# A change to a kernel

A Trainium2 kernel in Tile for eight cores. Each change is traced through the code before it is run; then its result is given, and at the end why.

## The inputs

From the reference program:

~~~python
D_MODEL = 2048
BATCH = 1
SEQ = 1024
DEPTH = 2
GRID_W = 64
CTX_LEN = 256
HEAD_DIM = 128
HALF_DIM = HEAD_DIM // 2
AXIS_FREQS = HEAD_DIM // 4
ROPE_THETA = 10000.0
N_HEADS_A = 8
N_KV_A = 2
N_HEADS_B = 8
N_KV_B = 2
G_A = N_HEADS_A // N_KV_A
G_B = N_HEADS_B // N_KV_B
Q_BLOCK = 128
WINDOW = 128
BAND = Q_BLOCK + 2 * WINDOW
ATTN_SCALE = HEAD_DIM ** -0.5
NEG_INF = -1e30
Q_W = (N_HEADS_A + N_HEADS_B) * HEAD_DIM
KV_A_W = N_KV_A * HEAD_DIM
KV_B_W = N_KV_B * HEAD_DIM
KV_W = 2 * KV_A_W + 2 * KV_B_W
ATTN_WIDTH = Q_W
EVEN_IN = Q_W + KV_W + ATTN_WIDTH
POOL_WIDTH = D_MODEL
POOL_SIZES = (2, 4, 8, 16)
N_POOL_GROUPS = len(POOL_SIZES)
POOL_GROUP = POOL_WIDTH // N_POOL_GROUPS
ODD_IN = 2 * POOL_WIDTH
EPS = 1e-6
N_EVEN = (DEPTH + 1) // 2
N_ODD = DEPTH // 2
kernel_name = 'hybrid_dit_gqa_window_pool_prefix'
_drawn_inputs = setup_float32
def setup_float32(seed: int = 0) -> dict:
    key = jax.random.key(0)
    ks = jax.random.split(key, 24)
    f32 = jnp.float32
    def nrm(k, shape, s):
        return jax.random.normal(k, shape, f32) * s
    return {
        'x': nrm(ks[0], (BATCH, SEQ, D_MODEL), 1.0),
        'c': nrm(ks[1], (BATCH, D_MODEL), 1.0),
        'ctx': nrm(ks[2], (BATCH, CTX_LEN, D_MODEL), 1.0),
        'c_ctx': nrm(ks[3], (D_MODEL,), 1.0),
        'ev_mod_w': nrm(ks[4], (N_EVEN, D_MODEL, 3 * D_MODEL), 0.5 * D_MODEL ** -0.5),
        'ev_mod_b': nrm(ks[5], (N_EVEN, 3 * D_MODEL), 0.02),
        'ev_pre_g': 1.0 + nrm(ks[6], (N_EVEN, D_MODEL), 0.05),
        'ev_post_g': 1.0 + nrm(ks[7], (N_EVEN, D_MODEL), 0.05),
        'ev_w_in': nrm(ks[8], (N_EVEN, D_MODEL, EVEN_IN), D_MODEL ** -0.5),
        'ev_q_norm': 1.0 + nrm(ks[9], (N_EVEN, HEAD_DIM), 0.05),
        'ev_k_norm': 1.0 + nrm(ks[10], (N_EVEN, HEAD_DIM), 0.05),
        'ev_sink': nrm(ks[11], (N_EVEN, N_HEADS_B), 0.5),
        'ev_w_out': nrm(ks[12], (N_EVEN, ATTN_WIDTH, D_MODEL), ATTN_WIDTH ** -0.5),
        'od_mod_w': nrm(ks[13], (N_ODD, D_MODEL, 3 * D_MODEL), 0.5 * D_MODEL ** -0.5),
        'od_mod_b': nrm(ks[14], (N_ODD, 3 * D_MODEL), 0.02),
        'od_pre_g': 1.0 + nrm(ks[15], (N_ODD, D_MODEL), 0.05),
        'od_post_g': 1.0 + nrm(ks[16], (N_ODD, D_MODEL), 0.05),
        'od_w_in': nrm(ks[17], (N_ODD, D_MODEL, ODD_IN), D_MODEL ** -0.5),
        'od_pool_w': nrm(ks[18], (N_ODD, N_POOL_GROUPS, POOL_GROUP, POOL_GROUP), POOL_GROUP ** -0.5),
        'od_pool_scale': 1.0 + nrm(ks[19], (N_ODD, POOL_WIDTH), 0.1),
        'od_w_out': nrm(ks[20], (N_ODD, POOL_WIDTH, D_MODEL), POOL_WIDTH ** -0.5),
    }
def setup_float32(seed=0):
    import zlib
    import numpy as np
    out = dict(_drawn_inputs(seed))
    spreads = {}
    factors = {'ev_pre_g': 3.188,
     'ev_post_g': 3.586,
     'ev_q_norm': 8.0,
     'ev_k_norm': 8.0,
     'ev_sink': 64.0,
     'od_mod_b': 2.739,
     'od_pre_g': 2.758,
     'od_post_g': 3.972}
    for name, (base, spread) in spreads.items():
        noise = np.random.default_rng([zlib.crc32(name.encode()), seed]).standard_normal(out[name].shape)
        drawn = base * np.exp(spread * noise) if base else spread * noise
        out[name] = __import__('jax').numpy.asarray(drawn.astype(out[name].dtype))
    for name, factor in factors.items():
        out[name] = (out[name] * factor).astype(out[name].dtype)
    return out
def setup_inputs():
    return {k: jnp.asarray(v).astype(jnp.bfloat16) for k, v in setup_float32(0).items()}
~~~

## The kernel

This version passes the check below. Parts that the changes do not touch are left out, as marked.

~~~python
from contextlib import ExitStack
import numpy as np
import ml_dtypes
from concourse import bass, mybir
from concourse.libnrt import (
    PhysicalAddress,
    get_dma_mask_from_physical,
    logical_to_physical_core_id,
)
F32 = mybir.dt.float32
F16 = mybir.dt.float16
BF = mybir.dt.bfloat16
ACTF = mybir.ActivationFunctionType
ALU = mybir.AluOpType
AX = mybir.AxisListType
POOL = mybir.EngineType.Pool
SP = mybir.EngineType.SP
EPS = 1e-6
SCALE = 128.0 ** -0.5
D = 2048
KT = 16
PACE = 3
PE, ACT, DVE = mybir.EngineType.PE, mybir.EngineType.Activation, mybir.EngineType.DVE
DEP = mybir.DependencyInfo(mybir.DependencyClass.Sync, mybir.DependencyReason.DATA)
def input_shard_spec():
    rows = ("core_a", "core_b")
    return {
        "x": (None, rows, None),
        "ctx": (None, rows, None),
        "ev_sink": (None, "hbm"),
        "od_pool_w": (None, "hbm", None, None),
        "od_pool_scale": (None, "hbm"),
        "od_w_out": (None, "hbm", None),
    }
# ... lines 35 to 47 left out
def _mask_consts():
    m = np.zeros((8, 128, 2, 256), np.float32)
    for pid in range(8):
        j, c = pid // 2, pid % 2
        blk = [2 * j, 2 * j + 1]
        for r in range(2):
            q = blk[r] * 128 + np.arange(128)
            outer = blk[r] + (1 if r else -1)
            for s, kb in enumerate((outer, blk[1 - r])):
                k = kb * 128 + np.arange(128)
# ... lines 58 to 71 left out
            def band(t_in):
                inside = (t_in[:, None] >= lo[None]) & (t_in[:, None] < hi[None])
                return inside / (hi - lo)[None] - (t_in[:, None] == t_out[None])
# ... lines 75 to 78 left out
def _peer(arm, r):
    src = int(arm) % 128
    dst = logical_to_physical_core_id(arm.logical - arm.logical % 8 + r, arm.node_id_4)
    pa = PhysicalAddress.from_phys(dst)
    return pa.rid, pa.pnc, get_dma_mask_from_physical(src, dst)
def _take(mask, n, taken=0):
    free = [e for e in range(16) if mask >> e & 1 and not taken >> e & 1]
    assert len(free) >= n, (mask, n, taken)
    return sum(1 << e for e in free[:n])
def kernel(tc, ins, outs):
# ... lines 89 to 100 left out
    fin = nc.dram_tensor("fin_gather", [1024, D], BF)
    g_row = nc.dram_tensor("g_row", [8, 256], F16)
    es = ExitStack()
    with es:
        order = ExitStack()
        def manual(*engines):
            order.close()
            order.enter_context(tc.manual_schedule(engines={SP, *engines}))
# ... lines 109 to 112 left out
        wk = es.enter_context(tc.sbuf_pool(name="wk", bufs=2))
        sm = es.enter_context(tc.sbuf_pool(name="sm", bufs=3))
        m1g = sb.tile([32, 256], F32, name="m1g")
        m2g = sb.tile([32, 256], F32, name="m2g")
        kvx = sb.tile([128, 2, 4, 640], F16, name="kvx")
        kx, vx = kvx[:, 0], kvx[:, 1]
        ro = [sb.tile([128, D], F16, name=f"ro{r}") for r in range(2)]
        halo = sb.tile([16, 1024], F16, name="halo")
# ... lines 121 to 127 left out
        x1 = [sb.tile([128, D], F16, name=f"x1_{r}") for r in range(2)]
        hh = sb.tile([128, 2, KT * 128], F16, name="hh")
        po = sb.tile([128, D], F16, name="po")
        gpg = sb.tile([128, D], F16, name="gpg")
        def send(dst, src, sem, rid, pnc, mask_, local=None):
            cc.remote_dma(dst, src, remote_sem=sem, pid=pnc, routing_id=rid, dma_engine_mask=mask_, local_sem=local)
        e1 = ExitStack()
        ep = e1.enter_context(tc.sbuf_pool(name="ep", bufs=1))
        hT = ep.tile([128, KT, 320], F16, name="hT")
        e2 = ExitStack()
        kp = e2.enter_context(tc.sbuf_pool(name="kp", bufs=1, reuse_waits="tile"))
        tkc, tks, tqc, tqs = (kp.tile([128, 2, 2, 128], F32, name=n) for n in ("tkc", "tks", "tqc", "tqs"))
        e0 = ExitStack()
        e0p = e0.enter_context(tc.sbuf_pool(name="e0p", bufs=1))
        def wtile(shape=(128, KT, 512)):
            return wp.tile(list(shape), BF, name="w", tag="w")
        def const(name, src, shape, dt, eng=pool):
            t = cst.tile(shape, dt, name=name)
            eng.dma_start(out=t[:], in_=src)
            return t
        xb = [sb.tile([128, D], BF, name=f"xb{r}") for r in range(2)]
        cv = cst.tile([128, 2, KT], BF, name="cv")
# ... lines 150 to 154 left out
        pg = cst.tile([40, 128], BF, name="pg")
# ... lines 156 to 159 left out
        snk = cst.tile([1, 4], BF, name="snk")
        postb = cst.tile([32, 256], BF, name="postb")
# ... lines 162 to 164 left out
        mb = cst.tile([1, 2, 3, 256], BF, name="mb")
# ... lines 166 to 180 left out
        nhalf = cst.tile([128, 8], F32, name="nhalf")
# ... lines 182 to 185 left out
        ones = cst.tile([1, 128], BF, name="ones")
        dve.memset(ones[:], 1.0)
        def rstd_of(ssq, n, width):
            ms = sm.tile([128, 8], F32, name="ms", tag="ms")
            dve.tensor_scalar(ms[:, :width], ssq, 1.0 / n, EPS, ALU.mult, ALU.add)
            rs = sm.tile([128, 8], F32, name="rs", tag="rs")
            pool.tensor_tensor(rs[:, :width], ms[:, :width], nhalf[:, :width], ALU.pow)
            return rs
        e3 = ExitStack()
        mmp = e3.enter_context(tc.psum_pool(name="mm1", bufs=5))
        tpp = e3.enter_context(tc.psum_pool(name="tp1", bufs=3))
        def mm():
            return mmp.tile([128, 512], F32, name="mm", tag="mm")
        def tp(dt=F16):
            return tpp.tile([128, 2048 // mybir.dt.size(dt)], dt, name="tp", tag="mm")
        cs = cst.tile([128, KT, 64], F16, name="cs")
        dve.memset(cs[:], 0.0)
        th = sm.tile([128, 2, KT], F32, name="th", tag="th")
        sl = sm.tile([128, 2, KT], F32, name="sl", tag="sl")
        xT = e0p.tile([128, KT, 320], F16, name="xT")
        ssx = cst.tile([128, 4], F32, name="ssx")
        dve.memset(ssx[:], 1.0)
        gm = mm()
        warm = mm()
        def heat(n):
            for _ in range(n):
                pe.matmul(warm[:], po[:, 0:128], hot, start=True, stop=True)
        def gemv(ks):
            for k in ks:
                for g in range(4):
                    v, third = g // 2, g % 2
                    pe.matmul(gm[32 * g:32 * g + 32, 0:256], cs[:, k, 32 * v:32 * v + 32], wm1[:, k, third * 256:(third + 1) * 256],
                              start=False, stop=(k == KT - 1), tile_position=(0, 32 * g))
        def flip(xh, rows, r):
            for k0 in range(0, KT, 8):
                t = tp()
                tv = t[:].rearrange("p (k r) -> p k r", k=8)
                for k in range(8):
                    pe.transpose(tv[:, k, :rows], xh[:rows, (k0 + k) * 128:(k0 + k + 1) * 128], i16[:rows, :rows])
                e = act.copy if (k0 == 0 or r == 1) else dve.tensor_copy
                e(xT[:, k0:k0 + 8, r * 128:r * 128 + rows], tv[:, :, :rows])
        def square(src, rows, cols, acc, eng):
            if eng is act:
                act.activation(x1[0][:rows, cols], src[:rows, cols], ACTF.Square, accum_out=acc)
            else:
                dve.scalar_tensor_tensor(x1[1][:rows, cols], src[:rows, cols], 1.0, src[:rows, cols], ALU.mult, ALU.mult,
                                         accum_out=acc)
# ... lines 233 to 236 left out
        for g in range(4):
            pe.matmul(gm[32 * g:32 * g + 32, 0:256], ones[0:1, 0:32], mb[0:1, 0, g % 2, :], start=True, stop=False, tile_position=(0, 32 * g))
        square(xb[0], 128, slice(0, 1024), ssx[:, 0:1], act)
        square(xb[0], 128, slice(1024, D), ssx[:, 1:2], dve)
# ... lines 241 to 248 left out
        pgT = cst.tile([128, 40], F32, name="pgT")
        dve.tensor_copy(pgT[:], pgt[:, 0:40])
        psh = cst.tile([128, 8], F32, name="psh")
# ... lines 252 to 256 left out
        m1 = wk.tile([128, 256], F32, name="m1", tag="jd", bufs=1)
        act.copy(m1[:], gm[:, 0:256])
        gate16 = cst.tile([1, 8], F16, name="gate16")
        mark = cst.tile([1, 8], F32, name="mark")
# ... lines 261 to 271 left out
        def load(dst, src, pace=PACE):
            paced.append(sp.dma_start(out=dst, in_=src))
            if len(paced) > pace:
                tc.add_manual_dep(paced[-1].ins, paced[-1 - pace].ins.name, DEP, reason="pace")
        def load_part(t, w, base, stride, hs=range(4)):
            for h in hs:
                load(t[:, h * 4:(h + 1) * 4, :],
                     w[0, :, bass.ds(cc_ * stride + base, 512)].rearrange(
                         "(k p) n -> p k n", p=128)[:, h * 4:(h + 1) * 4, :])
            return t
        def load_cols(w, base, stride):
            return load_part(wtile(), w, base, stride)
# ... lines 284 to 287 left out
        rope = wk.tile([128, 2, 2, 128], F32, name="rope", tag="jd", bufs=1)
        pool.dma_start(out=rope[:], in_=c_rope[bass.ds(ppid, 1), :, :, :, :].rearrange("o p r s n -> p (o r) s n"))
        load_part(wqa, win, 0, 512, range(1, 4))
        tc.add_manual_dep(paced[-3].ins, sent.ins.name, DEP, reason="sends first")
        cx = wk.tile([128, D], BF, name="cx", tag="jk", bufs=1)
# ... lines 293 to 301 left out
        mask = cst.tile([128, 2, 256], BF, name="mask")
        sp.dma_start(out=mask[:], in_=c_mask[bass.ds(pid, 1), :, :, :].rearrange("o p r n -> p (o r) n"))
        wza = wtile()
        load_part(wza, win, 3072, 512, range(0, 3))
        def load_rows(src):
            t = wtile((128, 4, D))
            for k in range(4):
                load(t[:, k, :], src.rearrange("(k p) n -> p k n", p=128)[:, k, :])
            return t
# ... lines 311 to 314 left out
        shT = cst.tile([128, 2, 16], F32, name="shT")
        scT = cst.tile([128, 2, 16], F32, name="scT")
# ... lines 317 to 322 left out
        def q_mm(br, r, q=None, ks=range(KT)):
            w = (wqa, wqb)[br]
            q = mm() if q is None else q
            for k in ks:
                pe.matmul(q[:], hT[:, k, r * 128:(r + 1) * 128], w[:, k, :], start=(k == 0), stop=(k == KT - 1))
            return q
        def h_row(k, r, eng):
            rows = slice(r * 128, (r + 1) * 128)
            if eng is act:
                act.activation(hT[:, k, rows], xT[:, k, rows], ACTF.Identity, scale=scT[:, 0, k:k + 1], bias=shT[:, 0, k:k + 1])
            else:
                dve.tensor_scalar(hT[:, k, rows], xT[:, k, rows], scT[:, 0, k:k + 1], shT[:, 0, k:k + 1], ALU.mult, ALU.add)
        for k in range(KT):
            h_row(k, 0, dve)
        qa = [mm() for _ in range(2)]
        q_mm(0, 0, qa[0], range(0, 8))
        flip(hh[:, 1, :], 128, 1)
        q_mm(0, 0, qa[0], range(8, KT))
        for k in range(KT):
            h_row(k, 1, dve if k % 2 else act)
        q_mm(0, 1, qa[1])
        ssc = cst.tile([64, 1], F32, name="ssc")
        square(cx, 64, slice(0, D), ssc[:], act)
        msc = cst.tile([64, 2], F32, name="msc")
# ... lines 347 to 355 left out
        dve.tensor_scalar(hh[0:64, 0, :], cx[0:64, :], msc[:, 1:2], None, ALU.mult)
        kvp = [mm() for _ in range(3)]
        def kv_mm(r, ks):
            for k in ks:
                if r < 2:
                    pe.matmul(kvp[r][:], hT[:, k, r * 128:(r + 1) * 128], wkv[:, k, :], start=(k == 0), stop=(k == KT - 1))
                    continue
                for br in range(2):
                    pe.matmul(kvp[2][64 * br:64 * br + 64, 0:256], hT[:, k, 256:320], wkv[:, k, br * 256:(br + 1) * 256],
                              start=(k == 0), stop=(k == KT - 1), tile_position=(0, 64 * br))
        for k in range(12):
            kv_mm(0, (k,))
            kv_mm(1, (k,))
            if k == 7:
                flip(hh[:, 0, :], 64, 2)
                for kk in range(KT):
                    dve.tensor_scalar(hT[:, kk, 256:320], xT[:, kk, 256:320], scT[:, 1, kk:kk + 1], shT[:, 1, kk:kk + 1], ALU.mult, ALU.add)
        e0.close()
        kw = e2.enter_context(tc.sbuf_pool(name="kw", bufs=2, reuse_waits="tile"))
# ... lines 375 to 377 left out
        qT = sb.tile([128, 2, 2, 4, 128], F16, name="qT")
        rsq = sb.tile([128, 2, 4], F32, name="rsq")
        def k_rope(r):
            kv = kvp[r]
            rk = sm.tile([128, 2], F32, name="rk", tag="rk")
            dve.memset(rk[:], 1.0)
            jk = wk.tile([128, D], BF, name="jk", tag="jk", bufs=1)
            ssq = sm.tile([128, 1], F32, name="ssq", tag="ssq")
            act.activation(jk[:, 0:128], kv[:, 0:128], ACTF.Square, accum_out=ssq[:])
            ms = sm.tile([128, 8], F32, name="ms", tag="ms")
# ... lines 388 to 390 left out
            t1 = kw.tile([128, 4, 128], F16, name="t1", tag="t1")
            t2 = kw.tile([128, 4, 128], F16, name="t2", tag="t2")
# ... lines 393 to 398 left out
            rot = kw.tile([128, 4, 128], F16, name="rot", tag="rot")
            dve.tensor_tensor(rot[:, 0:2, :], t1[:, 0:2, :], rk[:].unsqueeze(2).to_broadcast([128, 2, 128]), ALU.mult)
            return rot
        def k_ctx():
            kv = kvp[2]
            act.copy(vx[:, 0, 384:512], kv[:, 128:256])
            jk = wk.tile([128, D], BF, name="jk", tag="jk", bufs=1)
            ssq = sm.tile([128, 1], F32, name="ssq", tag="ssq")
            act.activation(jk[0:64, 0:128], kv[0:64, 0:128], ACTF.Square, accum_out=ssq[0:64, :])
            ms = sm.tile([128, 8], F32, name="ms", tag="ms")
            rs = sm.tile([128, 8], F32, name="rs", tag="rs")
            dve.tensor_scalar(ms[0:64, 0:1], ssq[0:64, :], 1.0 / 128, EPS, ALU.mult, ALU.add)
            pool.tensor_tensor(rs[0:64, 0:1], ms[0:64, 0:1], nhalf[0:64, 0:1], ALU.pow)
            rot = wk.tile([128, 128], F16, name="dg", tag="dg")
# ... lines 413 to 415 left out
        def q_rope(q, br, r):
            qv = q[:].rearrange("p (h n) -> p h n", h=4)
            if br == 0:
                jk = wk.tile([128, D], BF, name="jk", tag="jk", bufs=1)
                ssq4 = sm.tile([128, 4], F32, name="ssq4", tag="ssq4")
                for h in range(4):
                    act.activation(jk[:, h * 128:(h + 1) * 128], qv[:, h, :], ACTF.Square, accum_out=ssq4[:, h:h + 1])
                ms = sm.tile([128, 8], F32, name="ms", tag="ms")
                dve.tensor_scalar(ms[:, 0:4], ssq4[:], 1.0 / 128, EPS, ALU.mult, ALU.add)
                pool.tensor_tensor(rsq[:, r, :], ms[:, 0:4], nhalf[:, 0:4], ALU.pow)
            t1 = kw.tile([128, 4, 128], F16, name="t1", tag="t1")
            t2 = kw.tile([128, 4, 128], F16, name="t2", tag="t2")
# ... lines 428 to 431 left out
            rot = kw.tile([128, 4, 128], F16, name="rot", tag="rotq")
            dve.tensor_tensor(rot[:], t1[:], t2[:], ALU.add)
            return rot
        def q_flip(rot, br, r):
            t = tp()
            for h in range(4):
                pe.transpose(t[:, h * 128:(h + 1) * 128], rot[:, h, :], i16[:])
            act.copy(qT[:, br, r, :, :], t[:, 0:512].rearrange("p (h n) -> p h n", h=4))
        zs = sb.tile([128, 8, 256], F16, name="zs")
        def z_mm(z, blocks, x):
            for col, w, h in blocks:
                for k in range(KT):
                    pe.matmul(z[:, col * 128:(col + 1) * 128], w[:, k, h * 128:(h + 1) * 128], x(k),
                              start=(k == 0), stop=(k == KT - 1))
        def z_act(z, n):
            t = wk.tile([128, 512], F16, name="tz", tag="tz")
            act.activation(t[:, 0:n], z[:, 0:n], ACTF.Tanh, scale=0.5)
            return t
        def z_out(t, z, n, dst):
            dve.scalar_tensor_tensor(dst, t[:, 0:n].rearrange("p (b q) -> p b q", q=128), 1.0,
                                     z[:, 0:n].rearrange("p (b q) -> p b q", q=128), ALU.add, ALU.mult)
# ... lines 453 to 455 left out
        def exchange(kind, sem, local=None):
            for arm in tc.SwitchCoreId([POOL], n=128):
                me = arm.logical % 8
                j, c = me // 2, me % 2
                taken = 0
                for jj in sorted((x for x in range(4) if x != j), key=lambda x: x // 2 == j // 2):
                    rid, pnc, m = _peer(arm, 2 * jj + c)
                    m = _take(m, 8 if jj // 2 == j // 2 else 4, taken)
                    taken |= m
                    lo, hi = {1: (128, 640), 2: (128, 512), 3: (0, 512)}[(jj - j) % 4]
                    send(kvx[:, kind, (j - jj) % 4, lo:hi], kvx[:, kind, 0, lo:hi], sem, rid, pnc, m, local)
                if local is not None:
                    cc.wait_inc(local, 16, acquire_for_writing=[kvx[:, kind, 0, :]])
            cc.wait_inc(sem, 16, acquire=[kvx[:, kind, 1:4, :]], expected_ns=5000)
        exchange(1, s_v, s_l[2])
        qb = [mm()]
        q_mm(1, 0, qb[0])
        ktp = tp()
# ... lines 474 to 483 left out
        sent = pool.memset(mark[0:1, 0:1], 0.0)
        load_part(wza, win, 3072, 512, range(3, 4))
        tc.add_manual_dep(paced[-1].ins, sent.ins.name, DEP, reason="sends first")
        wzb = load_cols(win, 4096, 512)
# ... lines 488 to 491 left out
            tv = t[:].rearrange("p k (g n) -> p k g n", g=2)
            for g, (nm, third) in enumerate(pair):
                for h in range(2):
                    load(tv[:, h * 8:(h + 1) * 8, g, :],
                         ins[nm][0, :, bass.ds(pid * 256 + third * 2048, 256)].rearrange(
                             "(p k) n -> p k n", p=128)[:, h * 8:(h + 1) * 8, :])
            wm2.append(tv)
        sp.dma_start(out=postb[0::4, :], in_=ins["ev_post_g"][0, :].rearrange("(r n) -> r n", r=8))
        sp.dma_start(out=postb[3::4, :], in_=ins["od_post_g"][0, :].rearrange("(r n) -> r n", r=8))
        manual(PE, ACT, DVE)
        q_flip(rots[0], 0, 0)
        q_flip(rots[1], 0, 1)
        rot = q_rope(qb[0], 1, 0)
        q = q_mm(1, 1)
        q_flip(rot, 1, 0)
        rot = q_rope(q, 1, 1)
        z = tpp.tile([128, 512], F32, name="z0", tag="mm")
        for ks in (range(12), range(12, KT)):
            if ks[0]:
                q_flip(rot, 1, 1)
            for h in range(4):
                for k in ks:
                    pe.matmul(z[:, h * 128:(h + 1) * 128], wza[:, k, h * 128:(h + 1) * 128], hT[:, k, 0:128],
                              start=(h + k == 0), stop=(k == KT - 1 and h == 3))
        z_out(z_act(z, 512), z, 512, zs[:, 0:4, 0:128])
        rvc = sb.tile([128, 2, 256], F16, name="rvc")
        rav = vx.rearrange("p (b q) n -> p b q n", q=2)
        for br in range(2):
            for q in range(2):
                d = pool.tensor_copy(rvc[64 * q:64 * q + 64, :, br * 128:(br + 1) * 128], rav[64 * br:64 * br + 64, :, q, 384:512])
                tc.add_manual_dep(d.ins, sent.ins.name, DEP, reason="after the mark")
        e3.close()
        e2.close()
        e4 = ExitStack()
        sap = e4.enter_context(tc.psum_pool(name="sa_", bufs=1, reuse_waits="tile"))
        sbp = e4.enter_context(tc.psum_pool(name="sb_", bufs=1, reuse_waits="tile"))
        mmp = tpp = e4.enter_context(tc.psum_pool(name="mma", bufs=3, reuse_waits="tile"))
        ap_ = e4.enter_context(tc.sbuf_pool(name="att", bufs=2, reuse_waits="tile"))
        def outer(t, r):
            return t[:, 1, 0:128] if r else t[:, 3, 512:640]
        def scores_a(r, h):
            S = sap.tile([128, 1536], F32, name="SA", tag="SA")
            q = qT[:, 0, r, h, :]
            for jj in range(2):
                pe.matmul(S[:, jj * 512:(jj + 1) * 512], q,
                          kx[:, 2 * jj:2 * jj + 2, 128:384],
                          start=True, stop=True)
            pe.matmul(S[:, 1024:1280], q, kx[:, :, 384:448], start=True, stop=True)
            return S
        def scores_b(r, h):
            S = sbp.tile([128, 1024], F32, name="SB", tag="SB")
            q = qT[:, 1, r, h, :]
            pe.matmul(S[:, 0:256], ibf[:], mask[:, r, :], start=True, stop=False)
            pe.matmul(S[:, 0:128], q, outer(kx, r), start=False, stop=False)
            pe.matmul(S[:, 128:256], q, kx[:, 0, (1 - r) * 512:(1 - r) * 512 + 128], start=False, stop=True)
            pe.matmul(S[:, 256:512], q, kx[:, :, 448:512], start=True, stop=True)
            pe.matmul(S[:, 512:640], q, kx[:, 0, r * 512:r * 512 + 128], start=True, stop=True)
            pe.matmul(S[:, 640:641], ones[:], snk[0:1, h:h + 1], start=True, stop=True)
            return S
        def neg_max(S, scale=None):
            nm = sm.tile([128, 1], F32, name="nm", tag="nm")
            dve.tensor_reduce(nm[:], S, AX.X, ALU.max, negate=True)
            if scale is not None:
                dve.tensor_tensor(nm[:], nm[:], scale, ALU.mult)
            return nm
        def exp(S, nm, n, tag, scale=1.0):
            sm_ = sm.tile([128, 1], F32, name="sum", tag="sum")
            P = ap_.tile([128, n], F16, name="P", tag=tag)
            act.activation(P[:], S, ACTF.Exp, bias=nm[:, 0:1], scale=scale, accum_out=sm_[:])
            return P, sm_
        def normalise(P, sm_, n):
            ri = sm.tile([128, 1], F32, name="ri", tag="ri")
            dve.reciprocal(ri[:], sm_[:])
            dve.tensor_scalar(P[:, 0:n], P[:, 0:n], ri[:, 0:1], None, ALU.mult)
        def pv(r, PT):
            vA = [vx[:, b // 2, (b % 2) * 128 + 128:(b % 2) * 128 + 256] for b in range(8)] + [rvc[:, b, 0:128] for b in range(2)]
            own = [vx[:, 0, x * 512:x * 512 + 128] for x in range(2)]
            vB = [outer(vx, r), own[1 - r], rvc[:, 0, 128:256], rvc[:, 1, 128:256], own[r]]
            o = mm()
            for base, vs in ((0, vA), (10, vB)):
                col = slice(0, 128) if base == 0 else slice(128, 256)
                for b, v in enumerate(vs):
                    pe.matmul(o[:, col], v, PT[:, base + b, :], start=(b == 0), stop=(b == len(vs) - 1))
            return o
        def out_mm(src, w, r, n, ks=(0, 4, 1, 5, 2, 6, 3, 7), p=None, first=True, last=True):
            p = mm() if p is None else p
            for k in ks:
                pe.matmul(p[:], src[:, k, r * 128:(r + 1) * 128], w[k // 4][:, k % 4, n * 512:(n + 1) * 512], start=(first and k == ks[0]), stop=(last and k == ks[-1]))
            return p
        def swap(i, r, src, cols=slice(0, D)):
            sem = s_o[i]
            for arm in tc.SwitchCoreId([POOL], n=128):
                rid, pnc, m = _peer(arm, (arm.logical % 8) ^ 1)
                send(ro[r][:, cols], src[:, cols], sem, rid, pnc, m)
            cc.wait_inc(sem, 16, acquire=[ro[r][:, cols]], expected_ns=3000)
        def gemv2():
            gm = mm()
            for k in range(KT):
                for g in range(4):
                    pe.matmul(gm[32 * g:32 * g + 32, 0:256], cs[:, k, 0:32], wm2[g // 2][:, k, g % 2, :],
                              start=(k == 0), stop=False, tile_position=(0, 32 * g))
            for g in range(4):
                i, third = ((0, 2), (1, 0), (1, 1), (1, 2))[g]
                pe.matmul(gm[32 * g:32 * g + 32, 0:256], ones[0:1, 0:32], mb[0:1, i, third, :],
                          start=False, stop=True, tile_position=(0, 32 * g))
            m2 = ap_.tile([128, 256], F32, name="m2", tag="m2", bufs=1)
            act.copy(m2[:], gm[:, 0:256])
            i3 = cc.remote_dma_broadcast_einops(m2g[:], m2[0::32, :], remote_sem=s_m2, repeat="R p c -> S (R p) c")
            cc.wait_inc(s_m2, i3, acquire=[m2g[:]], expected_ns=3000)
        sh1 = cst.tile([128, 16], F32, name="sh1")
        sc1 = cst.tile([128, 16], F32, name="sc1")
        gp = sb.tile([32, 256], F16, name="gp")
        def gate_rows(i):
            for r2 in range(0, 8, 2):
                t = mm()
                for q in range(2):
                    row = (r2 + q) * 4 + 3 * i
                    pe.matmul(t[:, q * 256:(q + 1) * 256], i16[0:32, row:row + 1].to_broadcast([32, 128]), gp[:], start=True, stop=True)
                (act.copy if r2 % 4 else dve.tensor_copy)(gpg[:, r2 * 256:(r2 + 2) * 256], t[:])
        def modulation2():
            mt = mm()
            mtv = mt[:, 0:64].rearrange("p (b r g) -> p b r g", b=2, g=4)
            for b in range(2):
                pe.transpose(mt[:, b * 32:(b + 1) * 32], m2g[:, b * 128:(b + 1) * 128], i32[:])
            dve.tensor_copy(sh1[:].rearrange("p (r b) -> p b r", b=2), mtv[:, :, :, 1])
            dve.scalar_tensor_tensor(
                sc1[:].rearrange("p (r b) -> p b r", b=2), mtv[:, :, :, 2], 1.0,
                pgT[:, 16:32].rearrange("p (r b) -> p b r", b=2), ALU.add, ALU.mult)
            dve.tensor_tensor(gp[:], m2g[:], postb[:], ALU.mult)
            sp.dma_start(out=g_row[:, :], in_=gp[3::4, :])
        def sum_squares(x, n, acc, eng):
            if eng is act:
                jk = wk.tile([128, D], BF, name="jk", tag="jk", bufs=1)
                act.activation(jk[:, 0:n], x, ACTF.Square, accum_out=acc)
            else:
                jd = wk.tile([128, 1024], BF, name="jd", tag="jd", bufs=1)
                dve.scalar_tensor_tensor(jd[:, 0:n], x, 1.0, x, ALU.mult, ALU.mult, accum_out=acc)
        def chain_add(r, src, n=2):
            for i in range(n):
                c = slice(i * D // n, (i + 1) * D // n)
                dve.tensor_tensor(x1[r][:, c], src[:, c], ro[r][:, c], ALU.add)
        def chain_squares(r, n=2):
            ssq = sm.tile([128, 4], F32, name="ssqo", tag="ssqo")
            for i in range(n):
                sum_squares(x1[r][:, i * D // n:(i + 1) * D // n], D // n, ssq[:, i:i + 1], (act, dve)[i % 2])
            dve.reduce_sum(ssq[:, 0:1], ssq[:, 0:n], AX.X)
            return rstd_of(ssq[:, 0:1], D, 1)
        def chain_gate(r, rs, n=2):
            x, w = x1[r], D // n
            ssq = sm.tile([128, 4], F32, name="ssqo", tag="ssqo")
            for i in range(n):
                c = slice(i * w, (i + 1) * w)
                dve.tensor_tensor(x[:, c], x[:, c], gpg[:, c], ALU.mult)
                dve.tensor_scalar(x[:, c], x[:, c], rs[:, 0:1], None, ALU.mult)
                dve.tensor_tensor(x[:, c], x[:, c], xb[r][:, c], ALU.add)
                jk = wk.tile([128, D], BF, name="jk", tag="jk", bufs=1)
                act.activation(jk[:, 0:w], x[:, c], ACTF.Square, accum_out=ssq[:, i:i + 1])
            dve.reduce_sum(ssq[:, 0:1], ssq[:, 0:n], AX.X)
            rs1 = rstd_of(ssq[:, 0:1], D, 1)
            dg = wk.tile([128, 128], F16, name="dg", tag="dg")
            dve.tensor_scalar(dg[:], i16[:], rs1[:, 0:1], None, ALU.mult)
            return dg
        hv = hh[:].rearrange("p r (k n) -> p r k n", k=KT)
        def flip2(r, dg):
            for k0 in range(0, KT, 4):
                t = mm()
                for k in range(4):
                    pe.matmul(t[:, k * 128:(k + 1) * 128], x1[r][:, (k0 + k) * 128:(k0 + k + 1) * 128], dg[:], start=True, stop=True)
                for k in range(4):
                    kk = k0 + k
                    if k0 % 8:
                        act.activation(hv[:, r, kk, :], t[:, k * 128:(k + 1) * 128], ACTF.Identity,
                                       scale=sc1[:, kk:kk + 1], bias=sh1[:, kk:kk + 1])
                    else:
                        dve.tensor_scalar(hv[:, r, kk, :], t[:, k * 128:(k + 1) * 128], sc1[:, kk:kk + 1], sh1[:, kk:kk + 1], ALU.mult, ALU.add)
        heads = [(r, h) for r in range(2) for h in range(4)]
        zjobs = [(0, 1, 0), (1, 0, 0), (1, 0, 2), (1, 1, 0), (1, 1, 2), None, None, None]
        cur = last = None
        def finish(last):
            o, r, h = last
            o16 = ap_.tile([128, 2, 128], F16, name="o16", tag="o16")
            act.mul(o16[:], o[:, 0:256].rearrange("p (b n) -> p b n", b=2), 0.5)
            v = zs[:, h::4, r * 128:(r + 1) * 128]
            return lambda: dve.tensor_tensor(v, v, o16[:], ALU.mult)
        def po_n(n):
            (act.copy if n % 2 else dve.tensor_copy)(po[:, n * 512:(n + 1) * 512], out_mm(zs, wo, 0, n)[:])
        for i in range(-1, 8):
            more = i + 1 < 8
            times_y = None
            if more:
                r, h = heads[i + 1]
                SA = scores_a(r, h)
                SB = scores_b(r, h)
                if last is not None:
                    times_y = finish(last)
                nA = neg_max(SA[:, 0:1280], rsq[:, r, h:h + 1])
            elif last is not None:
                finish(last)()
            if cur is not None:
                PT = ap_.tile([128, 15, 128], F16, name="PT", tag="PT")
                t = tp()
                for b in range(8):
                    pe.transpose(t[:, b * 128:(b + 1) * 128], cur[0][:, b * 128:(b + 1) * 128], i16[:])
                act.copy(PT[:, 0:8, :], t[:].rearrange("p (b n) -> p b n", b=8))
            if more:
                PA, sA = exp(SA[:, 0:1280], nA, 1280, "PA", rsq[:, r, h:h + 1])
                nB = neg_max(SB[:, 0:641])
                if times_y is not None:
                    times_y()
                zjob = zjobs[i + 1]
                if zjob is not None:
                    zbr, zr, h0 = zjob
                    z, wz = mm(), (wza, wzb)[zbr]
                    hx = lambda k: hT[:, k, zr * 128:(zr + 1) * 128]
                    z_mm(z, [(0, wz, h0)], hx)
                    if i == -1:
                        z_mm(z, [(2, wza, 2), (3, wza, 3)], hx)
                elif i == 5:
                    po_n(2)
                elif i == 6:
                    gemv2()
                    sent = pool.memset(mark[0:1, 1:2], 0.0)
                    wi = ins["od_w_in"]
                    wu = [load_part(wtile(), wi, 0, 1024, range(0, 1))]
                    tc.add_manual_dep(paced[-1].ins, sent.ins.name, DEP, reason="sends first")
                    load_part(wu[0], wi, 0, 1024, range(1, 4))
                    wu.append(load_cols(wi, 512, 1024))
                    wz1 = [load_cols(wi, 2048 + g * 512, 1024) for g in range(2)]
            if i == 7:
                modulation2()
            if cur is not None:
                t = tp()
                for b in range(2):
                    pe.transpose(t[:, b * 128:(b + 1) * 128], cur[0][:, (8 + b) * 128:(9 + b) * 128], i16[:])
                for b in range(5):
                    pe.transpose(t[:, (2 + b) * 128:(3 + b) * 128], cur[1][:, b * 128:(b + 1) * 128], i16[:])
                dve.tensor_copy(PT[:, 8:15, :], t[:, 0:896].rearrange("p (b n) -> p b n", b=7))
            if more:
                normalise(PA, sA, 1280)
                PB, sB = exp(SB[:, 0:641], nB, 641, "PB")
                if zjob is not None:
                    z_mm(z, [(1, wz, h0 + 1)], hx)
                    nz = 512 if i == -1 else 256
                    zt = z_act(z, nz)
                normalise(PB, sB, 640)
                if zjob is not None:
                    z0 = h0 + 4 * zbr
                    z_out(zt, z, nz, zs[:, z0:z0 + nz // 128, zr * 128:(zr + 1) * 128])
            if i == 7:
                gate_rows(0)
                rs_e = chain_squares(0)
            if cur is not None:
                last = (pv(heads[i][0], PT), *heads[i])
            cur = (PA, PB) if more else None
            if i == 4:
                po_n(0)
                po_n(1)
            if i == 5:
                po_n(3)
                swap(0, 0, po)
            if i == 6:
                chain_add(0, po)
        finish(last)()
        e4.close()
        e1.close()
        lp = es.enter_context(tc.sbuf_pool(name="lp", bufs=1, reuse_waits="tile"))
        mmp = es.enter_context(tc.psum_pool(name="mm2", bufs=8, reuse_waits="tile"))
        u = lp.tile([128, 2, 1024], F16, name="u", tag="u")
        zs1 = lp.tile([128, 8, 256], F16, name="zs1")
        def u_block(r, g):
            p = mm()
            for k in range(KT):
                pe.matmul(p[:], hv[:, r, k, :], wu[g][:, k, :], start=(k == 0), stop=(k == KT - 1))
            (act.copy if g else dve.tensor_copy)(u[:, r, g * 512:(g + 1) * 512], p[:])
        def z_blocks(r, g, z, hs):
            z_mm(z, [(h, wz1[g], h) for h in hs], lambda k: hv[:, r, k, :])
            if hs[-1] == 3:
                t = z_act(z, 512)
                zp = wk.tile([128, 512], F16, name="zp", tag="jd", bufs=1)
                for d in range(4):
                    act.activation(zp[:, d * 128:(d + 1) * 128], z[:, d * 128:(d + 1) * 128], ACTF.Identity, scale=psh[:, g * 4 + d:g * 4 + d + 1])
                z_out(t, zp, 512, zs1[:, g * 4:g * 4 + 4, r * 128:(r + 1) * 128])
        def z_half(r, g, h0):
            z = mm()
            z_mm(z, [(h - h0, wz1[g], h) for h in (h0, h0 + 1)], lambda k: hv[:, r, k, :])
            t = z_act(z, 256)
            zp = wk.tile([128, 512], F16, name="zp", tag="jd", bufs=1)
            for d in range(2):
                act.activation(zp[:, d * 128:(d + 1) * 128], z[:, d * 128:(d + 1) * 128], ACTF.Identity, scale=psh[:, g * 4 + h0 + d:g * 4 + h0 + d + 1])
            z_out(t, zp, 256, zs1[:, g * 4 + h0:g * 4 + h0 + 2, r * 128:(r + 1) * 128])
        p3 = [out_mm(zs, wo, 1, n) for n in range(3)]
        dg_e = chain_gate(0, rs_e)
        act.copy(po[:, 0:512], p3[0][:])
        dve.tensor_copy(po[:, 512:1024], p3[1][:])
        act.copy(po[:, 1024:1536], p3[2][:])
        po_3 = out_mm(zs, wo, 1, 3, (0, 4, 1, 5), last=False)
        flip2(0, dg_e)
        out_mm(zs, wo, 1, 3, (2, 6, 3, 7), po_3, first=False)
        act.copy(po[:, 1536:2048], po_3[:])
        swap(1, 1, po)
        sp.dma_start(out=gate16[0:1, 0:1], in_=ro[1][0:1, 0:1])
        bt = lp.tile([128, 2, 2, 256], F16, name="bt")
        sp.dma_start(out=bt[:], in_=c_bt[bass.ds(pid, 1), :, :, :, :].rearrange("o p g r n -> p (o g) r n"))
        bth = lp.tile([16, 2, 256], F16, name="bth")
        sp.dma_start(out=bth[:], in_=c_bth[bass.ds(pid, 1), :, :, :].rearrange("o p g n -> p (o g) n"))
        plw = lp.tile([128, 2, 4, 512], BF, name="plw")
        for g in range(2):
            load(plw[:, g, :, :], ins["od_pool_w"][0, g, :, :].rearrange("(k p) n -> p k n", p=128))
        wo1 = [load_rows(ins["od_w_out"][0, br * 512:(br + 1) * 512, :]) for br in range(2)]
        u_block(0, 0)
        chain_add(1, po)
        rs_o = chain_squares(1)
        u_block(0, 1)
        dg_o = chain_gate(1, rs_o)
        z_blocks(0, 0, mm(), range(4))
        z = mm()
        z_blocks(0, 1, z, range(0, 2))
        flip2(1, dg_o)
        z_blocks(0, 1, z, range(2, 4))
        u_block(1, 0)
        u_block(1, 1)
# ... lines 813 to 823 left out
        for cb in range(0, 8, 2):
            g = cb // 4
            p = mm()
            for q in range(2):
                cols = slice((cb + q) * 128, (cb + q + 1) * 128)
                for r, n0, n in ((0, 0, 128), (1, 128, 128), (0, 128, 8), (1, 120, 8)):
                    pe.matmul(p[:, q * 256 + n0:q * 256 + n0 + n], u[:, r, cols], bt[:, g, r, n0:n0 + n], start=(n0 + q == 0), stop=False)
            pools.append(p)
        z10 = mm()
        z_blocks(1, 0, z10, range(0, 3))
        for cb in range(0, 8, 2):
            g, p = cb // 4, pools[cb // 2]
            for q in range(2):
                cols = slice((cb + q) * 128, (cb + q + 1) * 128)
                for n0 in (0, 248):
                    pe.matmul(p[:, q * 256 + n0:q * 256 + n0 + 8], halo[:, cols], bth[:, g, n0:n0 + 8], start=False, stop=(q == 1 and n0 > 0))
            (act.copy if cb % 4 else dve.tensor_copy)(plT[:, cb:cb + 2, :], p[:].rearrange("p (q n) -> p q n", q=2))
        po1 = [lp.tile([128, D], F16, name=f"po1_{r}") for r in range(2)]
        y1 = zs
        def mix(r, g):
            rows = slice(r * 128, (r + 1) * 128)
            p = mm()
            for dd in range(4):
                for k in range(4):
                    pe.matmul(p[:, dd * 128:(dd + 1) * 128], plw[:, g, k, dd * 128:(dd + 1) * 128], plT[:, g * 4 + k, rows],
                              start=(k == 0), stop=(k == 3))
            dve.tensor_tensor(y1[:, g * 4:g * 4 + 4, rows], p[:].rearrange("p (d n) -> p d n", d=4), zs1[:, g * 4:g * 4 + 4, rows], ALU.mult)
        dpid = dve.partition_id()
        dc = (dpid % 2) * 1024
        apid = act.partition_id()
        ac = (apid % 2) * 1024
        def add_squares(r, i, ssq, eng):
            g, c = po1[r], cols[i]
            dve.tensor_tensor(g[:, c], g[:, c], ro[r][:, c], ALU.add)
            sum_squares(g[:, c], 512, ssq[:, i:i + 1], eng)
        def gated(r, lo, n):
            c = slice(lo, lo + n)
            dve.tensor_tensor(ro[r][:, c], po1[r][:, c], gpg[:, c], ALU.mult)
        def rms(ssq):
            dve.reduce_sum(ssq[:, 0:1], ssq[:, 0:4], AX.X)
            return rstd_of(ssq[:, 0:1], D, 1)
        def x2_piece(r, lo, n, rs):
            dve.scalar_tensor_tensor(x2[r][:, lo:lo + n], ro[r][:, bass.ds(dc + lo, n)], rs[:, 0:1], x1[r][:, bass.ds(dc + lo, n)],
                                     ALU.mult, ALU.add)
        def give(r, lo, n, near, far, local=None):
            for arm in tc.SwitchCoreId([POOL], n=128):
                me = arm.logical % 8
                j, c = me // 2, me % 2
                if me == 0:
                    continue
                rid, pnc, m = _peer(arm, 0)
                piece = x2[r][:, lo:lo + n]
                send(fin[r * 512 + j * 128:r * 512 + (j + 1) * 128, c * 1024 + lo:c * 1024 + lo + n], piece,
                     near if j < 2 else far, rid, pnc, _take(m, 8), local)
                if local is not None:
                    cc.wait_inc(local, 8, acquire_for_writing=[piece])
        def store(r, lo, n, wait, parts, after=None):
            for arm in tc.SwitchCoreId([POOL, SP], n=128):
                if arm.logical % 8:
                    continue
                f = fin[r * 512:(r + 1) * 512, :].rearrange("(j p) (c n) -> j p c n", p=128, c=2)
                o = out[0, :, :].rearrange("(j r p) (c n) -> r j p c n", r=2, p=128, c=2)[r]
                if wait is not None:
                    cc.wait_inc(wait[0], wait[1], acquire=[f[wait[2], :, :, lo:lo + n]])
                for part in parts:
                    if part is None:
                        d = sp.dma_start(out=o[0, :, 0, lo:lo + n], in_=x2[r][:, lo:lo + n])
                    else:
                        js, c = part
                        d = sp.dma_start(out=o[js, :, c, lo:lo + n], in_=f[js, :, c, lo:lo + n])
                    if after is not None:
                        tc.add_manual_dep(d.ins, after.ins.name, DEP, reason="sends first")
        x2 = [lp.tile([128, D // 2], BF, name=f"x2_{r}", tag=("u", "x2")[r]) for r in range(2)]
        ssf = [sm.tile([128, 4], F32, name="ssf", tag="ssf") for _ in range(2)]
        cols = [slice(n * 512, (n + 1) * 512) for n in range(4)]
        halves = [slice(0, 1024), slice(1024, D)]
        def out_n(r, n, evac):
            p = out_mm(y1, wo1, r, n, range(8))
            if evac is not None:
                evac(po1[r][:, cols[n]], p[:])
            return p
        manual(PE, ACT, DVE, POOL)
        z_blocks(1, 0, z10, range(3, 4))
        mix(0, 0)
        mix(0, 1)
        out_n(0, 0, dve.tensor_copy)
        out_n(0, 1, act.copy)
        swap(2, 0, po1[0], halves[0])
        out_n(0, 2, dve.tensor_copy)
        out_n(0, 3, act.copy)
        swap(3, 0, po1[0], halves[1])
        add_squares(0, 0, ssf[0], act)
        add_squares(0, 1, ssf[0], act)
        gated(0, 0, 1024)
        z_half(1, 1, 0)
        z_half(1, 1, 2)
        add_squares(0, 2, ssf[0], act)
        add_squares(0, 3, ssf[0], dve)
        rs = rms(ssf[0])
        gated(0, 1024, 1024)
        mix(1, 0)
        mix(1, 1)
        x2_piece(0, 0, 1024, rs)
        give(0, 0, 1024, s_f[0], s_f[0])
        store(0, 0, 1024, None, [None])
        out_n(1, 0, act.copy)
        out_n(1, 1, act.copy)
        out_n(1, 2, act.copy)
        store(0, 0, 1024, (s_f[0], 56, slice(0, 4)), [(slice(0, 2), 1)])
        swap(4, 1, po1[1], slice(0, 1536))
        m4 = pool.memset(mark[0:1, 5:6], 0.0)
        store(0, 0, 1024, None, [(slice(2, 4), 1)], m4)
        for q in range(2):
            c = slice(1536 + q * 256, 1792 + q * 256)
            p = mm()
            for k in range(8):
                pe.matmul(p[:, 0:256], y1[:, k, 128:256], wo1[k // 4][:, k % 4, c], start=(k == 0), stop=(k == 7))
            (dve.tensor_copy if q else act.copy)(po1[1][:, c], p[:, 0:256])
        swap(5, 1, po1[1], slice(1536, D))
        m5 = pool.memset(mark[0:1, 6:7], 0.0)
        store(0, 0, 1024, None, [(slice(1, 4), 0)], m5)
        for i in range(3):
            add_squares(1, i, ssf[1], act)
        gated(1, 0, 1536)
        add_squares(1, 3, ssf[1], dve)
        rs = rms(ssf[1])
        gated(1, 1536, 512)
        t = wk.tile([128, 512], F16, name="tz", tag="tz")
# ... lines 952 to 964 left out
~~~

## The check

Each version is built for the chip and then run in the instruction-level simulator with its race detector on. The run must end, and the outputs must be finite and agree with the reference within bounds. A version can fail by a data race, a semaphore race, a deadlock, NaN or inf, wrong values, a read of memory that it has not written, or a refusal by the build. The simulator fills memory that was never written with NaN and refuses most reads of bytes that still belong to an earlier tile. Tile gives a tile its slot at its first write; tiles of one tag take their slots in the order in which the code first writes them, while other ready work may be reordered; a deadlock over slots is found when the kernel is built.

## Change 1, to the kernel above

~~~diff
--- before.py
+++ after.py
@@ -514,6 +514,9 @@
                     pe.matmul(z[:, h * 128:(h + 1) * 128], wza[:, k, h * 128:(h + 1) * 128], hT[:, k, 0:128],
                               start=(h + k == 0), stop=(k == KT - 1 and h == 3))
         z_out(z_act(z, 512), z, 512, zs[:, 0:4, 0:128])
+        z = tpp.tile([128, 512], F32, name="z0", tag="mm")
+        z_mm(z, [(h, wza, h) for h in range(2)], lambda k: hT[:, k, 128:256])
+        z_out(z_act(z, 256), z, 256, zs[:, 0:2, 128:256])
         rvc = sb.tile([128, 2, 256], F16, name="rvc")
         rav = vx.rearrange("p (b q) n -> p b q n", q=2)
         for br in range(2):
@@ -665,7 +668,7 @@
                     else:
                         dve.tensor_scalar(hv[:, r, kk, :], t[:, k * 128:(k + 1) * 128], sc1[:, kk:kk + 1], sh1[:, kk:kk + 1], ALU.mult, ALU.add)
         heads = [(r, h) for r in range(2) for h in range(4)]
-        zjobs = [(0, 1, 0), (1, 0, 0), (1, 0, 2), (1, 1, 0), (1, 1, 2), None, None, None]
+        zjobs = [(0, 1, 2), (1, 0, 0), (1, 0, 2), (1, 1, 0), (1, 1, 2), None, None, None]
         cur = last = None
         def finish(last):
             o, r, h = last
@@ -704,8 +707,6 @@
                     z, wz = mm(), (wza, wzb)[zbr]
                     hx = lambda k: hT[:, k, zr * 128:(zr + 1) * 128]
                     z_mm(z, [(0, wz, h0)], hx)
-                    if i == -1:
-                        z_mm(z, [(2, wza, 2), (3, wza, 3)], hx)
                 elif i == 5:
                     po_n(2)
                 elif i == 6:
@@ -731,12 +732,13 @@
                 PB, sB = exp(SB[:, 0:641], nB, 641, "PB")
                 if zjob is not None:
                     z_mm(z, [(1, wz, h0 + 1)], hx)
-                    nz = 512 if i == -1 else 256
-                    zt = z_act(z, nz)
+                    zt = z_act(z, 256)
+                elif i == 4:
+                    po_n(0)
                 normalise(PB, sB, 640)
                 if zjob is not None:
                     z0 = h0 + 4 * zbr
-                    z_out(zt, z, nz, zs[:, z0:z0 + nz // 128, zr * 128:(zr + 1) * 128])
+                    z_out(zt, z, 256, zs[:, z0:z0 + 2, zr * 128:(zr + 1) * 128])
             if i == 7:
                 gate_rows(0)
                 rs_e = chain_squares(0)
@@ -744,7 +746,6 @@
                 last = (pv(heads[i][0], PT), *heads[i])
             cur = (PA, PB) if more else None
             if i == 4:
-                po_n(0)
                 po_n(1)
             if i == 5:
                 po_n(3)
@@ -763,14 +764,17 @@
             for k in range(KT):
                 pe.matmul(p[:], hv[:, r, k, :], wu[g][:, k, :], start=(k == 0), stop=(k == KT - 1))
             (act.copy if g else dve.tensor_copy)(u[:, r, g * 512:(g + 1) * 512], p[:])
-        def z_blocks(r, g, z, hs):
+        def z_blocks(r, g, z, hs, now=True):
             z_mm(z, [(h, wz1[g], h) for h in hs], lambda k: hv[:, r, k, :])
             if hs[-1] == 3:
                 t = z_act(z, 512)
                 zp = wk.tile([128, 512], F16, name="zp", tag="jd", bufs=1)
                 for d in range(4):
                     act.activation(zp[:, d * 128:(d + 1) * 128], z[:, d * 128:(d + 1) * 128], ACTF.Identity, scale=psh[:, g * 4 + d:g * 4 + d + 1])
-                z_out(t, zp, 512, zs1[:, g * 4:g * 4 + 4, r * 128:(r + 1) * 128])
+                fin_z = lambda: z_out(t, zp, 512, zs1[:, g * 4:g * 4 + 4, r * 128:(r + 1) * 128])
+                if not now:
+                    return fin_z
+                fin_z()
         def z_half(r, g, h0):
             z = mm()
             z_mm(z, [(h - h0, wz1[g], h) for h in (h0, h0 + 1)], lambda k: hv[:, r, k, :])
@@ -778,7 +782,7 @@
             zp = wk.tile([128, 512], F16, name="zp", tag="jd", bufs=1)
             for d in range(2):
                 act.activation(zp[:, d * 128:(d + 1) * 128], z[:, d * 128:(d + 1) * 128], ACTF.Identity, scale=psh[:, g * 4 + h0 + d:g * 4 + h0 + d + 1])
-            z_out(t, zp, 256, zs1[:, g * 4 + h0:g * 4 + h0 + 2, r * 128:(r + 1) * 128])
+            return lambda: z_out(t, zp, 256, zs1[:, g * 4 + h0:g * 4 + h0 + 2, r * 128:(r + 1) * 128])
         p3 = [out_mm(zs, wo, 1, n) for n in range(3)]
         dg_e = chain_gate(0, rs_e)
         act.copy(po[:, 0:512], p3[0][:])
@@ -903,9 +907,10 @@
                 evac(po1[r][:, cols[n]], p[:])
             return p
         manual(PE, ACT, DVE, POOL)
-        z_blocks(1, 0, z10, range(3, 4))
+        z_rest = z_blocks(1, 0, z10, range(3, 4), now=False)
         mix(0, 0)
         mix(0, 1)
+        z_rest()
         out_n(0, 0, dve.tensor_copy)
         out_n(0, 1, act.copy)
         swap(2, 0, po1[0], halves[0])
@@ -915,14 +920,15 @@
         add_squares(0, 0, ssf[0], act)
         add_squares(0, 1, ssf[0], act)
         gated(0, 0, 1024)
-        z_half(1, 1, 0)
-        z_half(1, 1, 2)
+        z_half(1, 1, 0)()
+        z_rest = z_half(1, 1, 2)
         add_squares(0, 2, ssf[0], act)
         add_squares(0, 3, ssf[0], dve)
+        z_rest()
+        mix(1, 0)
+        mix(1, 1)
         rs = rms(ssf[0])
         gated(0, 1024, 1024)
-        mix(1, 0)
-        mix(1, 1)
         x2_piece(0, 0, 1024, rs)
         give(0, 0, 1024, s_f[0], s_f[0])
         store(0, 0, 1024, None, [None])
~~~

### Trace

1. The diff, hunk by hunk.
 - a: a second `z0` tile in `tpp` (tag "mm", 3 bufs). `z_mm` fills its columns 0:256 from `wza` heads 0 and 1 with `hT[:, k, 128:256]`, and `z_out` writes `zs[:, 0:2, 128:256]`.
 - b: `zjobs[0]` becomes `(0, 1, 2)`.
 - c: the extra two blocks at `i == -1` are removed.
 - d: `nz` becomes a fixed 256. `po_n(0)` moves between `exp(SB...)` and `normalise(PB...)` at `i == 4`.
 - e: the old `po_n(0)` is removed.
 - f: `z_blocks` gets `now=True` and can return its `z_out` as a closure.
 - g: `z_half` always returns its `z_out` as a closure.
 - h: the `z_out` of `z_blocks(1, 0, z10, ...)` is called after `mix(0, 0)` and `mix(0, 1)`.
 - i: `z_half(1, 1, 0)()` runs at once. `z_rest = z_half(1, 1, 2)` is called after two `add_squares`. `mix(1, 0)` and `mix(1, 1)` move ahead of `rms`.

2. Coverage of `zs`. The old first job wrote row half 1 of blocks 0 to 3. Now a writes blocks 0:2. Job `(0, 1, 2)` has `z0 = h0 + 4 * zbr = 2` and writes `zs[:, 2:4, 128:256]`, its blocks being `(0, wza, 2)` and `(1, wza, 3)`. Jobs 1 to 4 are unaltered: `(1,0,0)` gives 4:6 and `(1,0,2)` gives 6:8 for row half 0, and the `(1,1,*)` jobs give the same blocks for row half 1. All 8 blocks by 2 halves are written exactly once. `finish` multiplies row half 1 only once `last` is head `(1, 0)`, at i = 5, long after both writers.

3. PSUM flags in a. `z_mm` starts block 0 at k = 0 and stops it at k = 15, then starts block 1 in the same bank. Does that second start damage block 0? The Trainium skill's PSUM page says that a starting matmul clears the bank's written bits and not its data. Block 0 gets no further matmul, so its sums stay. `z_act(z, 256)` and `z_out(..., 256, ...)` read only columns 0:256, all of them written.

4. Slots in a. The `tpp` tiles before the new `z` are the `q_flip` transposes, released by `act.copy`, and the earlier `z0`, released by its `z_act` and `z_out`. Every one of those releases stands earlier in the code than the new first write. `tz` has 2 bufs, and each `t` is consumed by the next `z_out`. The new tile's readers precede `e3.close()`, and the next PSUM pools open with `reuse_waits="tile"`. `wza` and `hT[:, k, 128:256]` were already read by the old first job. This place closes.

5. `po_n(0)` at i = 4. `more` is true, and `zjobs[5]` is None, so the `elif i == 4` is reached. It reads `zs[:, k, 0:128]` for all k. Is head `(0, 3)` multiplied in by then? `last` was set to it at the end of i = 3. At i = 4 `times_y = finish(last)`, and `times_y()` runs right after `neg_max(SB...)`, ahead of the new `po_n(0)`. The values are final.

6. PSUM slots around that move, with 3 bufs in `mma`. The i = 4 tiles are t1, t2, p0, o4, p1. o3 is released by `act.mul` in `finish` at the top of i = 4, t1 by `act.copy`, t2 by `dve.tensor_copy`, and p0 by its own `dve.tensor_copy`. Each release precedes in code the tile that needs it, so in-order PE, ACT and DVE make no cycle. o4 is read at i = 5, and p1 still finds t1, t2 or p0's slot free.

7. The `now` path of `z_blocks`. Callers in the earlier section pass no `now`, so `fin_z()` runs at once. The h call writes `t` (tag "tz") and `zp` (tag "jd", `bufs=1`) on ACT. Then `mix(0, 0)` and `mix(0, 1)` use `mm()`, `plw`, `plT` and `zs1[..., 0:128]`, row half 0 only. Neither takes a "jd" or "tz" tile. `z_rest()` then reads `t` and `zp` and writes `zs1[:, 0:4, 128:256]`, ahead of `mix(1, 0)`, its reader. The deferral is sound here.

8. `z_half(1, 1, 0)()` consumes its `zp` at once, so the next "jd" tile can take the slot. `z_half(1, 1, 2)` then runs `z_mm`, `z_act` and two `act.activation(zp[...])` into
 `zp = wk.tile([128, 512], F16, name="zp", tag="jd", bufs=1)`.
 Its closure is still pending and will read `zp` on DVE.

9. What comes between that and `z_rest()`? First `add_squares(0, 2, ssf[0], act)`: a `dve.tensor_tensor`, and `sum_squares` in its ACT branch, which takes tag "jk". No clash. Then `add_squares(0, 3, ssf[0], dve)`: another `dve.tensor_tensor`, and the DVE branch:
 `jd = wk.tile([128, 1024], BF, name="jd", tag="jd", bufs=1)`
 `dve.scalar_tensor_tensor(jd[:, 0:n], x, 1.0, x, ...)`.
 That is the same pool `wk`, the same tag "jd" and one slot. Does a free slot exist at this write? The slot belongs to `zp`, whose last accessor is the `z_out` in `z_rest()`: `dve.scalar_tensor_tensor(dst, t..., 1.0, z..., ALU.add, ALU.mult)` with `z = zp`. A tile's release depends on all of its accessors, that one included.

10. Could the scheduler place `z_rest()`'s DVE instruction first? `manual(PE, ACT, DVE, POOL)` is in force for this section, so DVE keeps code order: add (0,3), squares into `jd`, then `z_out`. The write to `jd` waits for `zp`'s release. `zp`'s release waits for `z_out`, and `z_out` stands behind the `jd` write on DVE. That is a cycle of two instructions on one engine. Before the change `z_out` came ahead of both `add_squares`, so `zp` was freed in time. Later tiles of the tag cannot help, because only this slot exists.

11. Remaining pieces. After `z_rest()`, `mix(1, 0)` reads `zs1[:, 0:4, 128:256]` (h) and `mix(1, 1)` reads 4:8, from the two `z_half` closures. `rms` reads `ssf[0][:, 0:4]`, all four columns written by the `add_squares` calls. `gated(0, 1024, 1024)` writes `ro[0]` columns whose data `add_squares` has already consumed. The `z_rest` name is rebound only after its first closure was called. No second fault is visible.

12. Weighing. Hunks a to e keep coverage, slots and order, and h is sound because no "jd" tile falls in its gap. Hunk i puts a DVE "jd" tile between `zp`'s writes and its last read, with one slot and a fixed DVE order. That holds on every schedule and is found over slots when the kernel is built. No data is reached to be wrong. The forecast is a slot deadlock.

Verdict before the run: it deadlocks (chance of passing: 3 in 100).

### Result

The version deadlocked.

~~~text
concourse.bass_interp.DeadlockException: Deadlock detected!
Tile jd_4217 (needed by I-4218, InstTensorScalarPtr from kernel.py::631) is waiting for a slot of tag 'jd' (without tag= or offset=, a tile's tag is its name) of pool 'wk' (bufs=1); all of that tag's slots are held by zp_4210.
If the tiles on a line above must be live at the same time, raise bufs= for their tag or give some of them another tag.
Core 0, ins I-4219, InstTensorScalarPtr from kernel.py::451 deadlocked waiting for instruction I-4218, InstTensorScalarPtr from kernel.py::631 to start in instruction I-4219
Core 0, ins I-4237, InstTensorTensor from kernel.py::854 deadlocked waiting for instruction I-4219, InstTensorScalarPtr from kernel.py::451 to start in instruction I-4237
Core 0, ins I-4255, InstTensorTensor from kernel.py::854 deadlocked waiting for instruction I-4219, InstTensorScalarPtr from kernel.py::451 to complete in instruction I-4255
Core 0, ins I-4255, InstTensorTensor from kernel.py::854 deadlocked waiting for instruction I-4237, InstTensorTensor from kernel.py::854 to start in instruction I-4255
Core 0, ins I-4256, InstTensorReduce from kernel.py::867 deadlocked waiting for instruction I-4218, InstTensorScalarPtr from kernel.py::631 to complete in instruction I-4256
Core 0, ins I-4256, InstTensorReduce from kernel.py::867 deadlocked waiting for instruction I-4255, InstTensorTensor from kernel.py::854 to start in instruction I-4256
Core 0, ins I-4258, InstTensorScalarPtr from kernel.py::190 deadlocked waiting for instruction I-4256, InstTensorReduce from kernel.py::867 to complete in instruction I-4258
Core 0, ins I-4260, InstTensorTensor from kernel.py::192 deadlocked waiting for instruction I-4258, InstTensorScalarPtr from kernel.py::190 to complete in instruction I-4260
Core 0, ins I-4261, InstTensorTensor from kernel.py::865 deadlocked waiting for instruction I-4258, InstTensorScalarPtr from kernel.py::190 to start in instruction I-4261
[cut]
~~~

## Trying a fix

Steps 9 and 10 found it: zp_4210 is the second z_half's zp, jd_4217 the squares' tile, I-4218 its DVE write, I-4219 z_out. z_out must precede that write; swapping the calls keeps the deferral past add_squares(0, 2, ...).

~~~diff
--- before.py
+++ after.py
@@ -924,6 +924,6 @@
         z_rest = z_half(1, 1, 2)
         add_squares(0, 2, ssf[0], act)
+        z_rest()
         add_squares(0, 3, ssf[0], dve)
-        z_rest()
         mix(1, 0)
         mix(1, 1)
~~~

With z_out ahead of the jd write on DVE, zp has had its last reader and the one slot becomes free. The add_squares(0, 2, ...) call still inside the gap takes only tag jk. The swap adds no tile and no space, and zs1 is still written before both mix calls. A value error or race elsewhere in the change could have been hidden by the refusal at build, but coverage and slot order recount cleanly. Chance of passing: 93 in 100.

The patched version passed the check.

The pass confirms the diagnosis; the patched version was not run on a chip. The patch cures the fault for the check. The deferred `z_out` still passes `add_squares(0, 2, ...)`, but no longer the add and squares of the fourth call. "z_out must precede that write" holds only while both tiles share the slot: a tag of its own for `zp` or `jd` would be another way out, if SBUF has room; no run tried it. No run tested the other hunks alone.

## Why change 1 failed

The deciding rule comes from the code and the message: the tag "jd" has one slot, released after the last accessor, and `manual(PE, ACT, DVE, POOL)` keeps DVE in code order.

The kernel before the change holds the same `add_squares(0, 3, ssf[0], dve)`. There `z_half` called `z_out` itself, so the last read of `zp` stood ahead of the `jd` write.

On a chip. The build stops while the instructions are being ordered, so no program exists and nothing reaches a chip.

The trace in hindsight. Steps 8 to 10 decided it, and they hold. Step 4's list of earlier `tpp` tiles is too short: the transposes of `flip` and `ktp = tp()` also come before the new `z`. The patched version keeps the new tile and passes, so this did not matter.

The patched version also keeps the deferral after `z_blocks(1, 0, z10, ...)`, the moved `po_n(0)` and the earlier `mix(1, 0)` and `mix(1, 1)`. Its pass agrees with what steps 2 to 7 and 11 closed, though no run tested these hunks one by one. The release of `ktp`, which step 4 omits, is not in the printed lines; the steps that decided the forecast rest on printed lines alone.

To carry over. When a tile's last read is moved into a closure called later, list every tile of the same pool and tag first written between that tile's own first write and the call. With `bufs=1` and a manually ordered engine, one such write on the engine of the deferred read stops the build.
